# A change to a kernel

A Trainium2 kernel in Tile. Each change is traced through the code before it is run; then its result is given, and at the end why.

## The inputs

From the reference program:

~~~python
D_MODEL = 2048
BATCH = 1
SEQ = 512
DEPTH = 1
N_MIXERS = 3
EPS = 1e-6
GLA_HEADS = 4
GLA_DK = D_MODEL // 2
GLA_DV = D_MODEL
GLA_HK = GLA_DK // GLA_HEADS
GLA_HV = GLA_DV // GLA_HEADS
GLA_RANK = 16
GLA_TAU = 16.0
GLA_CHUNK = 64
GLA_IN = 2 * GLA_DK + 2 * GLA_DV + GLA_RANK
POOL_WINDOWS = (2, 4, 8, 16)
POOL_GROUPS = 4
POOL_GW = D_MODEL // POOL_GROUPS
DIFF_HEADS = 8
DIFF_HD = D_MODEL // DIFF_HEADS // 2
DIFF_VD = 2 * DIFF_HD
Q_BLOCK = 128
REL_BUCKETS = 32
REL_MAX_DIST = 128
FFN_HIDDEN = ((8 * D_MODEL + 3 * 256 - 1) // (3 * 256)) * 256
N_GLA = (DEPTH + 2) // N_MIXERS
N_POOL = (DEPTH + 1) // N_MIXERS
N_DIFF = DEPTH // N_MIXERS
kernel_name = "hybrid_gla_pool_diffattn_trunk"
_drawn_inputs = setup_inputs
def setup_inputs(seed: int = 0) -> dict:
    key = jax.random.key(seed)
    ks = jax.random.split(key, 20)
    D = D_MODEL
    nrm = jax.random.normal
    out_scale = (2 * DEPTH) ** -0.5
    return {
        "x": nrm(ks[0], (BATCH, SEQ, D), jnp.float32),
        "norm_g": 1.0 + 0.02 * nrm(ks[1], (DEPTH, 2, D), jnp.float32),
        "gla_w_in": nrm(ks[2], (N_GLA, D, GLA_IN), jnp.float32) * D ** -0.5,
        "gla_w_a2": nrm(ks[3], (N_GLA, GLA_RANK, GLA_DK), jnp.float32) * GLA_RANK ** -0.5,
        "gla_b_a": 0.1 * nrm(ks[4], (N_GLA, GLA_DK), jnp.float32),
        "gla_g_norm": 1.0 + 0.02 * nrm(ks[5], (N_GLA, GLA_HV), jnp.float32),
        "gla_w_out": nrm(ks[6], (N_GLA, GLA_DV, D), jnp.float32) * GLA_DV ** -0.5 * out_scale,
        "pool_w": nrm(ks[7], (N_POOL, POOL_GROUPS, POOL_GW, POOL_GW), jnp.float32) * POOL_GW ** -0.5,
        "pool_scale": 1.0 + 0.1 * nrm(ks[8], (N_POOL, D), jnp.float32),
        "diff_w_in": nrm(ks[9], (N_DIFF, D, 3 * D), jnp.float32) * D ** -0.5,
        "diff_q_gain": 1.0 + 0.02 * nrm(ks[10], (N_DIFF, DIFF_HD), jnp.float32),
        "diff_k_gain": 1.0 + 0.02 * nrm(ks[11], (N_DIFF, DIFF_HD), jnp.float32),
        "diff_lambda": 0.1 * nrm(ks[12], (N_DIFF, 4, DIFF_HD), jnp.float32),
        "diff_sub_gain": 1.0 + 0.02 * nrm(ks[13], (N_DIFF, DIFF_VD), jnp.float32),
        "diff_w_out": nrm(ks[14], (N_DIFF, D, D), jnp.float32) * D ** -0.5 * out_scale,
        "rel_bias": 0.5 * nrm(ks[15], (REL_BUCKETS, 2 * DIFF_HEADS), jnp.float32),
        "ffn_w_gu": nrm(ks[16], (DEPTH, D, 2 * FFN_HIDDEN), jnp.float32) * D ** -0.5,
        "ffn_w_down": nrm(ks[17], (DEPTH, FFN_HIDDEN, D), jnp.float32) * FFN_HIDDEN ** -0.5 * out_scale,
    }
def setup_inputs(seed=0):
    import zlib
    import numpy as np
    out = dict(_drawn_inputs(seed))
    spreads = {}
    factors = {'norm_g': 2.774, 'gla_b_a': 3.188, 'gla_g_norm': 6.643}
    for name, (base, spread) in spreads.items():
        noise = np.random.default_rng([zlib.crc32(name.encode()), seed]).standard_normal(out[name].shape)
        drawn = base * np.exp(spread * noise) if base else spread * noise
        out[name] = __import__('jax').numpy.asarray(drawn.astype(out[name].dtype))
    for name, factor in factors.items():
        out[name] = (out[name] * factor).astype(out[name].dtype)
    return out
~~~

## The kernel

This version passes the check below.

~~~python
from contextlib import ExitStack
import concourse.bass as bass
import concourse.tile as tile
from concourse import mybir
from concourse._compat import with_exitstack
F32 = mybir.dt.float32
F32R = mybir.dt.float32r
U8 = mybir.dt.uint8
AF = mybir.ActivationFunctionType
ALU = mybir.AluOpType
PSUM = bass.MemoryType.PSUM
P = 128
S = 512
D = 2048
KT = D // P
H = 4
HK = 256
HV = 512
DK = 1024
RANK = 16
FF = 5632
G = 512
EPS = 1e-6
TAU = 16.0
AHEAD = 3
WARM = 12
N_FG = FF // G
DOWN = ((1, (0, 1)), (0, (0, 1, 2)), (1, (2, 3, 4)), (0, (3, 4, 5)), (1, (5, 6, 7)), (0, (6, 7, 8)), (1, (8, 9, 10)), (0, (9, 10)))
LEVELS = (2, 8, 32)
UNITS = {2: 16, 8: 48, 32: 192, 128: 768}
def f32(ap):
    return ap.bitcast(F32)
@with_exitstack
def trunk_kernel(ctx: ExitStack, tc: tile.TileContext, xT, cst, masks, wa2r, w_in, w_out, w_gu, w_down, out):
    nc = tc.nc
    ctx.enter_context(tc.manual_schedule())
    const = ctx.enter_context(tc.tile_pool(name="const", bufs=1))
    wp = ctx.enter_context(tc.tile_pool(name="wp", bufs=3))
    sa = ctx.enter_context(tc.tile_pool(name="sa", bufs=1))
    dram = ctx.enter_context(tc.tile_pool(name="dram", bufs=1, space=bass.MemoryType.DRAM))
    edge = ctx.enter_context(tc.tile_pool(name="edge", bufs=1, side="right"))
    edge.tile([P, 24], F32, name="edge")
    front = ExitStack()
    rawp = front.enter_context(tc.tile_pool(name="rawp", bufs=2, side="right"))
    tmp = front.enter_context(tc.tile_pool(name="tmp", bufs=2, side="right"))
    ob = front.enter_context(tc.tile_pool(name="ob", bufs=1, side="right"))
    ps = ExitStack()
    acc_ps = ps.enter_context(tc.tile_pool(name="acc_ps", bufs=5, space=PSUM))
    mis_ps = ps.enter_context(tc.tile_pool(name="mis_ps", bufs=3, space=PSUM))
    def acc_bank():
        return acc_ps.tile([P, G], F32, tag="acc", name="acc")
    def mis_bank():
        return mis_ps.tile([P, G], F32, tag="mis", name="mis")
    def temp(n=S):
        return tmp.tile([P, S], F32, tag="t", name="t", bufs=4)[:, 0:n]
    queue, side = [], []
    def step(q):
        while q:
            if next(q[0], q) is not q:
                return True
            q.pop(0)
        return False
    def tick():
        a = step(queue)
        return step(side) or a
    def flush():
        while tick():
            pass
    stream = []
    for h in range(H):
        stream += [(w_in, c, (h * HK, DK + h * HK)) for c in range(0, KT, 2)]
        stream += [(w_in, c, (2 * DK + h * HV,)) for c in range(0, KT, 2)]
    for h in range(H):
        stream += [(w_in, c, (2 * DK + D + h * HV,)) for c in range(0, KT, 2)]
    for n in range(4):
        stream += [(w_out, c, (n * G,)) for c in range(0, KT, 2)]
    stream.reverse()
    raws, ahead = [], []
    def fetch(first=False):
        if not stream:
            return
        src, k0, cols = stream.pop()
        raw = rawp.tile([P, 2, G], F32, tag="raw", name="raw")
        w = G // len(cols)
        step = 1 if first else 2
        for c in range(0, 2, step):
            for i, n0 in enumerate(cols):
                nc.sync.dma_start(
                    raw[:, c : c + step, i * w : (i + 1) * w],
                    src[(k0 + c) * P : (k0 + c + step) * P, n0 : n0 + w].rearrange("(c p) f -> p c f", p=P),
                )
        raws.append(raw)
    def split(first=False):
        if not raws:
            return
        raw = raws.pop(0)
        hi = wp.tile([P, 2, G], F32R, tag="hi", name="hi")
        lo = wp.tile([P, 2, G], F32R, tag="lo", name="lo")
        for c in (slice(0, 1), slice(1, 2)) if first else (slice(0, 2),):
            nc.scalar.copy(hi[:, c], raw[:, c])
            nc.vector.tensor_sub(lo[:, c], raw[:, c], f32(hi[:, c]))
        ahead.append((hi, lo))
        fetch()
    def next_w():
        while len(ahead) < AHEAD and raws:
            split()
        return ahead.pop(0)
    def prod3(out, a, b, start, stop):
        (ah, al), (bh, bl) = a, b
        nc.tensor.matmul(out, ah, bh, start=start, stop=False)
        nc.tensor.matmul(out, ah, bl, start=False, stop=False)
        nc.tensor.matmul(out, al, bh, start=False, stop=stop)
    def group(act, nk, by_token=False):
        banks = [acc_bank() for _ in range(4)]
        for c in range(0, nk, 2):
            while len(act) < c + 2:
                assert tick()
            hi, lo = next_w()
            for j in range(4):
                js = slice(j * P, (j + 1) * P)
                for i in range(2):
                    k = c + i
                    xh, xl = act[k]
                    if by_token:
                        prod3(banks[j], (xh[:, js], xl[:, js]), (hi[:, i, :], lo[:, i, :]), k == 0, k == nk - 1)
                    else:
                        prod3(banks[j], (hi[:, i, js], lo[:, i, js]), (xh, xl), k == 0, k == nk - 1)
                if j == 1 or (j == 3 and c < nk - 2):
                    tick()
        return banks
    def rsqrt(src_ps, n, y, temps=None):
        a, t = temps or (temp(y.shape[1]), temp(y.shape[1]))
        nc.vector.tensor_scalar(a, src_ps, 1.0 / n, EPS, ALU.mult, ALU.add)
        nc.scalar.activation(t, a, AF.Ln)
        nc.scalar.activation(y, t, AF.Exp, scale=-0.5)
        nc.vector.tensor_mul(t, y, y)
        nc.vector.tensor_mul(t, t, a)
        nc.vector.tensor_scalar(t, t, -0.5, 1.5, ALU.mult, ALU.add)
        nc.vector.tensor_mul(y, y, t)
    def split_scaled(src, g, hi, lo):
        nc.scalar.activation(hi, src, AF.Copy, scale=g)
        nc.vector.scalar_tensor_tensor(lo, src, g, f32(hi), ALU.mult, ALU.subtract)
    def add_square(dst, src, first):
        if first:
            nc.gpsimd.tensor_mul(dst, src, src)
        else:
            sq = temp()
            nc.scalar.activation(sq, src, AF.Square)
            nc.gpsimd.tensor_add(dst, dst, sq)
    c_sb = const.tile([P, 48 + P], F32, name="c_sb")
    eye = c_sb[:, 48:]
    g1, g2, b_a, g_n = c_sb[:, 0:16], c_sb[:, 16:32], c_sb[:, 32:40], c_sb[:, 40:44]
    R1 = tmp.tile([P, S], F32, tag="R1", name="R1", bufs=1)
    r1c = const.tile([P, 4], F32, name="r1c")
    r2c = const.tile([P, 4], F32, name="r2c")
    ones = const.tile([P, P], F32, name="ones")
    ssq = tmp.tile([P, S], F32, tag="ssq", name="ssq", bufs=1)
    st = [ob.tile([P, 4, S], F32, tag=f"ob{h}", name="xst") for h in range(H)]
    gl_stack = ExitStack()
    gl = gl_stack.enter_context(tc.tile_pool(name="gl", bufs=1))
    wa_raw = gl.tile([P, 1024], F32, tag="k", name="wa_raw")[:, 0 : KT * RANK].rearrange("p (c r) -> p c r", r=RANK)
    w2r = gl.tile([P, DK], F32, tag="q", name="w2r")
    wa = gl.tile([P, KT, 4, 2, RANK], F32R, tag="qt", name="wa")
    mk = gl.tile([P, 3 * S], U8, name="mk")
    w2 = gl.tile([P, DK], F32R, name="w2")
    a_hl = gl.tile([P, S], F32R, name="a_hl")
    xr = [st[c // 4][:, c % 4, :] for c in range(KT)]
    X = []
    def load_x(c, n):
        nc.sync.dma_start(st[c // 4][:, c % 4 : c % 4 + n, :], xT[c * P : (c + n) * P, :].rearrange("(c p) t -> p c t", p=P))
    def take_x(c):
        t = sa.tile([P, 2, S], F32R, tag=f"e{c % 4}{c // 4}", name="x")
        hi, lo = t[:, 0, :], t[:, 1, :]
        split_scaled(xr[c], g1[:, c : c + 1], hi, lo)
        X.append((hi, lo))
    def rms_rows(src, n, dst):
        b = mis_bank()
        nc.tensor.matmul(b, ones, src, start=True, stop=True)
        yield
        rsqrt(b, n, dst)
    nc.scalar.dma_start(st[0][:, 0, :], xT[0:P, :])
    nc.scalar.dma_start(c_sb, cst)
    nc.scalar.preload_act_table_set("natural_log_exp_and_others")
    fetch(first=True)
    nc.scalar.dma_start(st[0][:, 1, :], xT[P : 2 * P, :])
    load_x(2, 2)
    fetch()
    nc.vector.memset(ones, 1.0)
    b = mis_bank()
    for _ in range(WARM):
        nc.tensor.matmul(b[:, 0:P], ones, ones, start=True, stop=True)
    take_x(0)
    split(first=True)
    load_x(4, 2)
    load_x(6, 2)
    for c in (1, 2, 3):
        take_x(c)
    def start():
        for c in range(0, KT, 2):
            if c + 8 < KT:
                load_x(c + 8, 2)
            for k in (c + 4, c + 5):
                if k < KT:
                    take_x(k)
            for k in (c, c + 1) if c < 12 else range(c, KT):
                add_square(ssq, xr[k], k == 0)
            if c in (4, 6, 8):
                i = (c - 4) // 2 * S
                m = temp()
                nc.scalar.dma_start(m, masks[:, i : i + S])
                nc.gpsimd.tensor_copy(mk[:, i : i + S], m)
            if c == 4:
                nc.scalar.dma_start(
                    wa_raw, w_in[:, 2 * DK + 2 * D : 2 * DK + 2 * D + RANK].rearrange("(c p) r -> p c r", p=P)
                )
                nc.scalar.dma_start(w2r, wa2r)
            if c == 8:
                for r in range(4):
                    nc.scalar.copy(wa[:, :, r, 0, :], wa_raw)
                    nc.vector.tensor_sub(wa[:, :, r, 1, :], wa_raw, f32(wa[:, :, r, 0, :]))
            if c == 10:
                nc.scalar.copy(w2, w2r)
                nc.vector.tensor_sub(w2[64:128, :], w2r[64:128, :], f32(w2[64:128, :]))
            yield
            if c < 12:
                yield
            else:
                break
        b = mis_bank()
        for k in range(KT):
            w = wa[:, k].rearrange("p a b r -> p (a b r)")
            nc.tensor.matmul(b, w, X[k][0], start=k == 0, stop=False)
            nc.tensor.matmul(b, w, X[k][1], start=False, stop=k == KT - 1)
        r = mis_bank()
        nc.tensor.matmul(r, ones, ssq, start=True, stop=True)
        c = mis_bank()
        for t in range(4):
            nc.tensor.matmul(c[:, t : t + 1], ssq[:, t * P : (t + 1) * P], ones[:, 0:1], start=True, stop=True)
        yield
        rsqrt(r, D, R1)
        yield
        yield
        at = temp()
        nc.vector.tensor_mul(at, b, R1)
        nc.scalar.copy(a_hl, at)
        for p0 in (32, 96):
            nc.vector.tensor_sub(a_hl[p0 : p0 + 32, :], at[p0 : p0 + 32, :], f32(a_hl[p0 : p0 + 32, :]))
        rsqrt(c[:, 0:4], D, r1c)
        yield
    scored = []
    def project_qk(h):
        banks = group(X, KT)
        while len(scored) < h:
            assert tick()
        q = gl.tile([P, 2, S], F32, tag="q", name="q")
        k = gl.tile([P, 2, S], F32, tag="k", name="k")
        for c in range(2):
            nc.vector.scalar_tensor_tensor(q[:, c, :], banks[c], HK**-0.5, R1, ALU.mult, ALU.mult)
        for c in range(2):
            nc.vector.tensor_mul(k[:, c, :], banks[2 + c], R1)
        tick()
        return q, k
    def project_v(h):
        banks = group(X, KT, by_token=True)
        vh = gl.tile([P, 3, HV], F32R, tag="vh", name="vh")
        v3 = gl.tile([P, HV], F32, tag="v3", name="v3")
        if h < H - 1:
            vl = ob.tile([P, 4, HV], F32R, tag=f"ob{H-1}", name="vl")
        else:
            vl = gl.tile([P, 4, HV], F32R, tag="PX", name="vl")
        for j in range(4):
            r = r1c[:, j : j + 1]
            if j == 3:
                nc.scalar.activation(v3, banks[j], AF.Copy, scale=r)
            else:
                nc.scalar.activation(vh[:, j, :], banks[j], AF.Copy, scale=r)
                nc.vector.scalar_tensor_tensor(vl[:, j, :], banks[j], r, f32(vh[:, j, :]), ALU.mult, ALU.subtract)
        tick()
        return vh, vl, v3
    def log_gate(h):
        if h > 0:
            yield
        PX = gl.tile([P, 2, 2, S], F32, tag="PX", name="PX")
        Pt = PX[:, 0]
        nc.gpsimd.memset(PX[:, 1], 0.0)
        gates.append((Pt, PX[:, 1]))
        bs = []
        for c in range(2):
            d = 2 * h + c
            b = mis_bank()
            nc.tensor.matmul(b, w2[:, d * P : (d + 1) * P], a_hl, start=True, stop=True)
            bs.append(b)
        yield
        us = [temp(), temp()]
        for c, b in enumerate(bs):
            d = 2 * h + c
            nc.scalar.activation(us[c], b, AF.Abs, bias=b_a[:, d : d + 1])
            nc.vector.tensor_scalar(Pt[:, c, :], b, b_a[:, d : d + 1], 0.0, ALU.add, ALU.min)
        for c in range(2):
            nc.scalar.activation(us[c], us[c], AF.Exp, scale=-1.0)
        for c in range(2):
            nc.scalar.activation(us[c], us[c], AF.Ln, bias=1.0)
            nc.vector.tensor_sub(Pt[:, c, :], Pt[:, c, :], us[c])
        yield
    def halves(t, h_):
        v = t.rearrange("p c (b two i) -> p (c b) two i", two=2, i=h_)
        return v[:, :, 0, :], v[:, :, 1, :]
    def scores(h, q, k, sc):
        Pt, Xt = gates[h]
        Sd, Sh, Sl = sc
        nc.gpsimd.memset(Sd, 0.0)
        def advance(h_):
            pl, pu = halves(Pt, h_)
            xl_, _ = halves(Xt, h_)
            n = pl.shape[1]
            tot_u = pu[:, :, h_ - 1 : h_].to_broadcast([P, n, h_])
            tot_l = pl[:, :, h_ - 1 : h_].to_broadcast([P, n, h_])
            nc.gpsimd.tensor_add(xl_, xl_, tot_u)
            nc.vector.tensor_add(pu, pu, tot_l)
        def factors(b):
            n, u = 256 // b, UNITS[b]
            kt = gl.tile([P, 2, S], F32, tag="kt", name="kt")
            qt = gl.tile([P, 2048], F32, tag="qt", name="qt")
            D = qt[:, 0 : n * u].rearrange("p (n u) -> p n u", u=u)
            Pv = Pt.rearrange("p c (n f) -> p (c n) f", f=4 * b)
            qv = q.rearrange("p c (n f) -> p (c n) f", f=4 * b)
            P4 = Pv.rearrange("p n (r i) -> p n r i", i=b)
            nc.scalar.activation(kt, Xt, AF.Exp, scale=1.0 / TAU)
            nc.vector.tensor_add(
                D[:, :, 3 * b : 5 * b].rearrange("p n (r i) -> p n r i", i=b),
                P4[:, :, 2:4, :],
                P4[:, :, 1:3, b - 1 : b].to_broadcast([P, n, 2, b]),
            )
            nc.vector.tensor_add(
                D[:, :, 5 * b : 6 * b], D[:, :, 4 * b : 5 * b], Pv[:, :, 2 * b - 1 : 2 * b].to_broadcast([P, n, b])
            )
            nc.scalar.activation(D[:, :, 0 : 3 * b], Pv[:, :, b : 4 * b], AF.Exp, scale=1.0 / TAU)
            nc.scalar.activation(D[:, :, 3 * b : 6 * b], D[:, :, 3 * b : 6 * b], AF.Exp, scale=1.0 / TAU)
            nc.gpsimd.tensor_mul(kt, kt, k)
            nc.vector.tensor_mul(D[:, :, 0 : 3 * b], D[:, :, 0 : 3 * b], qv[:, :, b : 4 * b])
            nc.vector.tensor_mul(D[:, :, 3 * b : 5 * b], D[:, :, 3 * b : 5 * b], qv[:, :, 2 * b : 4 * b])
            nc.vector.tensor_mul(D[:, :, 5 * b : 6 * b], D[:, :, 5 * b : 6 * b], qv[:, :, 3 * b : 4 * b])
            if b == 2:
                nc.gpsimd.tensor_copy(D[:, :, 12:16], qv[:, :, 1:8:2])
            return kt, qt
        def diagonal():
            e = temp()
            ev = e.rearrange("p (c t) -> p c t", c=2)
            nc.gpsimd.tensor_mul(ev, q[:, :, 0:S:2], k[:, :, 0:S:2])
            nc.gpsimd.tensor_add(e[:, 0:256], e[:, 0:256], e[:, 256:512])
            return e
        def diagonal_take(e):
            b = mis_bank()
            nc.tensor.matmul(b[:, 0:256], ones, e[:, 0:256], start=True, stop=True)
            yield
            nc.vector.copy_predicated(Sd[:, 0:S:2], mk[:, 1280:1536], b[:, 0:256])
        def products(b, kt, qt):
            w = 128 // (4 * b) * UNITS[b]
            out = []
            for gp in range(2):
                bk = mis_bank()
                for g in range(2):
                    gg = 2 * gp + g
                    for c in range(2):
                        o = (4 * c + gg) * w
                        nc.tensor.matmul(
                            bk[:, g * w : (g + 1) * w],
                            kt[:, c, gg * P : (gg + 1) * P],
                            qt[:, o : o + w],
                            start=c == 0,
                            stop=c == 1,
                        )
                out.append(bk[:, 0 : 2 * w])
            return out
        def take(b, out, m0):
            for gp, bk in enumerate(out):
                u = UNITS[b]
                src = bk.rearrange("p (n u) -> p n u", u=u)
                msk = mk[:, m0 : m0 + bk.shape[1]].rearrange("p (n u) -> p n u", u=u)
                dst = Sd[:, gp * 256 : gp * 256 + 256].rearrange("p (n f) -> p n f", f=4 * b)
                parts = [(0, 3, 1), (3, 5, 2), (5, 6, 3)]
                for x0, x1, r in parts:
                    nc.vector.copy_predicated(
                        dst[:, :, r * b : 4 * b], msk[:, :, x0 * b : x1 * b], src[:, :, x0 * b : x1 * b]
                    )
                if b == 2:
                    nc.vector.copy_predicated(dst[:, :, 1:8:2], msk[:, :, 12:16], src[:, :, 12:16])
        OFF = (0, 512, 896)
        advance(1)
        f = factors(2)
        yield
        e = diagonal()
        m0 = 0
        for b in LEVELS:
            advance(b)
            advance(2 * b)
            yield
            yield
            out = products(b, *f)
            yield
            if b == 2:
                side.append(diagonal_take(e))
            f = factors(4 * b)
            take(b, out, m0)
            m0 += out[0].shape[1]
            yield
        for j in range(3):
            nc.scalar.copy(Sh[:, OFF[j] : OFF[j] + P], Sd[:, j * P : (j + 1) * P])
            nc.vector.tensor_sub(
                Sl[:, OFF[j] : OFF[j] + P], Sd[:, j * P : (j + 1) * P], f32(Sh[:, OFF[j] : OFF[j] + P])
            )
        yield
        kt, qt = f
        at = {(0, 1): 0, (1, 2): 1, (2, 3): 2, (0, 2): 3, (1, 3): 4, (0, 3): 5}
        yield
        out = [mis_bank(), mis_bank()]
        spans = [out[0][:, 0:384], out[1][:, 0:256], out[1][:, 256:384]]
        for j in range(3):
            for t in range(j + 1, 4):
                for c in range(2):
                    o = c * 768 + at[j, t] * P
                    nc.tensor.matmul(
                        spans[j][:, (t - j - 1) * P : (t - j) * P],
                        kt[:, c, j * P : (j + 1) * P],
                        qt[:, o : o + P],
                        start=c == 0,
                        stop=c == 1,
                    )
        scored.append(h)
        if h < H - 1:
            side.append(log_gate(h + 1))
        yield
        for j in range(3):
            o = slice(OFF[j] + P, OFF[j] + (4 - j) * P)
            nc.scalar.copy(Sh[:, o], spans[j])
            nc.vector.tensor_sub(Sl[:, o], spans[j], f32(Sh[:, o]))
    def attend(h, v, sc):
        (vh, vl, v3), (Sd, Sh, Sl) = v, sc
        ot = ob.tile([P, 4, G], F32, tag=f"ob{h}", name=f"oT{h}")
        oT.append(ot)
        so = gl.tile([P, S], F32, tag="so", name="so")
        def take(vt, b):
            nc.scalar.activation(oT[h][:, vt, :], b, AF.Copy)
            add_square(so, oT[h][:, vt, :], vt == 0)
        b = None
        for vt in range(4):
            prev, b = b, mis_bank()
            vs = slice(vt * P, (vt + 1) * P)
            for j, o in enumerate((0, 512, 896)):
                r = slice(o, o + (4 - j) * P)
                prod3(b[:, j * P :], (vh[:, j, vs], vl[:, j, vs]), (Sh[:, r], Sl[:, r]), j == 0, False)
            nc.tensor.matmul(b[:, 384:512], v3[:, vs], Sd[:, 384:512], start=False, stop=True)
            if prev is not None:
                take(vt - 1, prev)
            yield
            yield
        take(3, b)
        def finish():
            Rh = gl.tile([P, S], F32, tag="Rh", name="Rh")
            yield
            yield from rms_rows(so, HV, Rh)
            for vt in range(4):
                nc.gpsimd.tensor_mul(oT[h][:, vt, :], oT[h][:, vt, :], Rh)
        side.append(finish())
    queue.append(start())
    gates, oT = [], []
    for h in range(H):
        q, k = project_qk(h)
        if h == 0:
            queue.append(log_gate(h))
        Sc = (
            gl.tile([P, S], F32, tag="Sd", name="Sd"),
            gl.tile([P, 1152], F32R, tag="Sh", name="Sh"),
            gl.tile([P, 1152], F32R, tag="Sl", name="Sl"),
        )
        queue.append(scores(h, q, k, Sc))
        v = project_v(h)
        queue.append(attend(h, v, Sc))
    O = []
    def gate(h, banks):
        rs = []
        for j in range(4):
            rr = temp()
            nc.vector.tensor_mul(rr, banks[j], R1)
            rs.append(rr)
        def rest():
            for j in range(4):
                rr = rs[j]
                nc.scalar.activation(rr, rr, AF.Silu)
                nc.vector.scalar_tensor_tensor(rr, oT[h][:, j, :], g_n[:, j : j + 1], rr, ALU.mult, ALU.mult)
                hi = sbp.tile([P, S], F32R, tag=f"bh{4*h+j}", name="oh")
                lo = sbp.tile([P, S], F32R, tag=f"bl{4*h+j}", name="ol")
                nc.scalar.copy(hi, rr)
                nc.vector.tensor_sub(lo, rr, f32(hi))
                O.append((hi, lo))
                yield
        queue.append(rest())
        tick()
    banks = group(X, KT)
    flush()
    gl_stack.close()
    sb_stack = ExitStack()
    sbp = sb_stack.enter_context(tc.tile_pool(name="sbp", bufs=1, reuse_waits="tile"))
    gate(0, banks)
    for h in range(1, H):
        gate(h, group(X, KT))
    forms = {}
    def quarters(g):
        return g[:, 0:2, 0:256], g[:, 0:2, 256:512], g[:, 2:4, 0:256], g[:, 2:4, 256:512]
    def split_into(f, hi, lo, src):
        if f == "l2":
            nc.scalar.activation(hi, src, AF.Copy, scale=-1.0)
            nc.vector.scalar_tensor_tensor(lo, src, -1.0, f32(hi), ALU.mult, ALU.subtract)
        else:
            nc.scalar.copy(hi, src)
            nc.vector.tensor_sub(lo, src, f32(hi))
    def form_tile(f, n):
        forms[f, n] = t = (sa if f[0] == "e" else late).tile([P, 2, 2, 256], F32R, tag=f"{f}{n}", name="f" + f[0])
        return t
    def split_form(f, n, src):
        t = form_tile(f, n)
        split_into(f, t[:, 0], t[:, 1], src)
    A4 = []
    x1d = [dram.tile([P, 4, S], F32, name=f"x1d{n}") for n in range(4)]
    lated = [dram.tile([P, 4, S], F32, name=f"lated{n}") for n in range(4)]
    def load_residual():
        for n in range(4):
            t = ob.tile([P, 4, S], F32, tag=f"ob{n}", name=f"A{n}")
            for j in range(4):
                k = 4 * n + j
                nc.gpsimd.dma_start(t[:, j, :], xT[k * P : (k + 1) * P, :])
            A4.append(t)
        yield
    queue.append(load_residual())
    ssq2 = [tmp.tile([P, S], F32, tag="ssq", name="ssq2", bufs=1)]
    def early(n, g):
        a11, a21, a12, a22 = quarters(g)
        s1 = temp().rearrange("p (i t) -> p i t", i=2)
        split_form("e0", n, a11)
        yield
        nc.vector.tensor_add(s1, a21, a22)
        split_form("e1", n, s1)
        yield
        nc.vector.tensor_sub(a21, a11, a21)
        nc.vector.tensor_sub(a11, s1, a11)
        split_form("e2", n, a11)
        yield
        split_form("e3", n, a12)
        nc.vector.tensor_sub(a12, a12, a11)
        nc.gpsimd.dma_start(lated[n], g)
    def residual(n, banks):
        t = A4[n]
        for j in range(4):
            nc.vector.tensor_add(t[:, j, :], t[:, j, :], banks[j])
        def squares():
            for j in range(4):
                sq = temp()
                if n == j == 0:
                    nc.gpsimd.tensor_mul(ssq2[0], t[:, j, :], t[:, j, :])
                    continue
                nc.scalar.activation(sq, t[:, j, :], AF.Square)
                if n == j == 3:
                    ssq2.append(sp.tile([P, S], F32, tag="u0", name="ssq2"))
                nc.gpsimd.tensor_add(ssq2[-1], ssq2[0], sq)
                if j % 2:
                    yield
        def rest():
            g = t
            if n == 3:
                g = ob.tile([P, 4, S], F32, tag="ob0", name="G3")
            else:
                nc.gpsimd.dma_start(x1d[n], t)
                yield from squares()
            for j in range(4):
                k = 4 * n + j
                nc.scalar.activation(g[:, j, :], t[:, j, :], AF.Copy, scale=g2[:, k : k + 1])
                if j % 2 and n < 3:
                    yield
            yield from early(n, g)
            if n == 3:
                nc.gpsimd.dma_start(x1d[n], t)
                yield from squares()
        if n < 3:
            queue.append(rest())
            tick()
        return rest
    for n in range(3):
        residual(n, group(O, KT))
    last_banks = group(O, KT)
    while queue:
        tick()
    sb_stack.close()
    ffn = ctx.enter_context(ExitStack())
    rw = ffn.enter_context(tc.tile_pool(name="rw", bufs=1, reuse_waits="tile"))
    sp = ffn.enter_context(tc.tile_pool(name="sp", bufs=1, reuse_waits="tile"))
    groups = [(w_gu, range(4), (fg * G, FF + fg * G)) for fg in range(N_FG)]
    groups += [(w_down, chunks, (2 * p * G, (2 * p + 1) * G)) for p, chunks in DOWN]
    PHASES = (
        ("e0", 0, "x", None),
        ("e1", 0, "y", (0, 1, 0)),
        ("e2", 0, "x", (0, 2, 0)),
        ("l1", 2, "y", (1, 2, 1)),
        ("l0", 1, "x", None),
        ("e3", 2, "z", (0, 0, 2)),
        ("l2", 0, "x", None),
    )
    jobs = [(g, ph, j) for g in range(len(groups)) for ph in range(7) for j in range(len(groups[g][1]))]
    first_of = {}
    for m, (g, ph, j) in enumerate(jobs):
        first_of.setdefault((g, ph), m)
    w_at = {}
    def load(g, blk, j):
        if g >= len(groups) or j >= len(groups[g][1]):
            return
        src, chunks, cols = groups[g]
        slot = min(blk, 2)
        t = rw.tile([P, 2, G], F32, tag=f"r{(slot + g) % 3}{j}", name="raw")
        k0 = 4 * chunks[j] + (2 if blk > 1 else 0)
        n0 = cols[0] if blk in (0, 3) else cols[1]
        nc.sync.dma_start(t, src[k0 * P : (k0 + 2) * P, n0 : n0 + G].rearrange("(c p) f -> p c f", p=P))
        w_at[g, slot, j] = t
    added, split_done = set(), []
    def add_stage(m):
        if m >= len(jobs) or m in added:
            return
        added.add(m)
        g, ph, j = jobs[m]
        if (op := PHASES[ph][3]) is not None:
            to, a, b = (w_at[g, slot, j] for slot in op)
            nc.vector.tensor_sub(to, a, b)
    def split_stage(m):
        if m >= len(jobs):
            return
        g, ph, j = jobs[m]
        raw = w_at[g, PHASES[ph][1], j]
        hi = wp.tile([P, 2, G], F32R, tag="hi", name="hi")
        lo = wp.tile([P, 2, G], F32R, tag="lo", name="lo")
        nc.scalar.copy(hi, raw)
        nc.vector.tensor_sub(lo, raw, f32(hi))
        ahead.append((hi, lo))
        split_done.append(m)
        if ph == 3:
            load(g, 3, j)
        elif ph > 3:
            load(g + 1, ph - 4, j)
            if j == len(groups[g][1]) - 1:
                for k in range(j + 1, 4):
                    load(g + 1, ph - 4, k)
    for blk in range(3):
        for j in range(4):
            load(0, blk, j)
    split_stage(0)
    split_stage(1)
    add_stage(4), add_stage(5)
    split_stage(2)
    last = residual(3, last_banks)()
    ps.close()
    zz_ps = ffn.enter_context(tc.tile_pool(name="zz_ps", bufs=1, space=PSUM, reuse_waits="tile"))
    banks_of = [2, 1, 0]
    def bank(tag, bufs=1):
        return zz_ps.tile([P, G], F32, tag=tag, name="bank", bufs=bufs)
    first_banks = {q: [bank(f"q{pr}{i}") for i in range(2)] for q, pr in (("z", 0), ("y", 1), ("x", 2))}
    def piece(dt=F32):
        return tr.tile([P, S], dt, tag="p", name="piece")
    def half_view(t):
        return t.rearrange("p (i t) -> p i t", i=2)
    due = {}
    def at(m, fn):
        due.setdefault(m, []).append(fn)
    def late_form(f, n, q):
        t = half_view(piece())
        nc.gpsimd.dma_start(t, quarters(lated[n])[q])
        return lambda: split_form(f, n, t)
    def late_load(f, n, q, m):
        at(m, lambda: at(m + 2, late_form(f, n, q)))
    for i, (f, q) in enumerate((("l1", 2), ("l0", 1), ("l2", 3))):
        for n in range(4):
            late_load(f, n, q, (5 + 2 * n, 12 + n, 17 + n)[i])
    def second_norm():
        c = bank("tb", 2)
        for t in range(4):
            nc.tensor.matmul(c[:, t : t + 1], ssq2[-1][:, t * P : (t + 1) * P], ones[:, 0:1], start=True, stop=True)
        z = sp.tile([P, S], F32, tag="u1", name="z")
        rsqrt(c[:, 0:4], D, r2c, (z[:, 0:4], z[:, 8:12]))
    at(8, second_norm)
    hT = [dram.tile([P, 4, S], F32, name=f"hT{fg}") for fg in range(N_FG)]
    sums = [dram.tile([P, 2, 256], F32, name=f"sums{n}") for n in range(2 * N_FG)]
    hF = {(f, c): dram.tile([P, 2, 2, 256], F32, name=f"hF{f}{c}") for c in range(N_FG) for f, _, _, _ in PHASES}
    def take_gate_up(g, ph, XYZ, keep):
        fg = g
        for i in range(2):
            r1, r2 = r2c[:, i : i + 1], r2c[:, 2 + i : 3 + i]
            x, y, z = (XYZ[q][i] if q in XYZ else None for q in "xyz")
            if ph in (0, 1, 2):
                tag = ("s", "v", "u")[ph]
                t = keep[tag, i] = sp.tile([P, S], F32, tag=f"{tag}{i}", name=tag)
                nc.scalar.copy(t, y if ph == 1 else x)
            elif ph == 3:
                nc.vector.tensor_add(keep["u", i], keep["u", i], y)
            elif ph == 4:
                nc.vector.tensor_add(keep["v", i], keep["v", i], x)
            elif ph == 5:
                nc.vector.tensor_add(keep["s", i], keep["s", i], z)
                nc.scalar.activation(keep["s", i], keep["s", i], AF.Silu, scale=r1)
                nc.vector.scalar_tensor_tensor(keep["u", i], keep["u", i], r1, keep["s", i], ALU.mult, ALU.mult)
            else:
                nc.scalar.activation(keep["s", i], x, AF.Silu, scale=r2)
                nc.vector.scalar_tensor_tensor(keep["v", i], keep["v", i], r2, keep["s", i], ALU.mult, ALU.mult)
        if ph == 6:
            m = first_of[g, 6] + len(groups[g][1]) - 1
            def turn(jf):
                b = bank("tb", 2)
                for t, src in enumerate((keep["u", 0], keep["u", 1], keep["v", 0], keep["v", 1])):
                    nc.tensor.transpose(b[:, t * P : (t + 1) * P], src[:, jf * P : (jf + 1) * P], eye)
                p = piece()
                nc.scalar.copy(p, b)
                nc.gpsimd.dma_start(hT[fg][:, jf, :], p)
            for jf in range(4):
                at(m + 3 + jf, lambda jf=jf: turn(jf))
            gap = 3 if fg < N_FG - 1 else 5
            for i, f in enumerate(("e0", "e1", "e2", "l1", "l0", "e3", "l2")):
                at(m + 8 + gap * i, lambda f=f, m=m + 10 + gap * i: at(m, build(f, fg)))
    O = {}
    o_tiles = {}
    def out_block(tt, nb):
        if (tt, nb) not in O:
            pool, tag = {
                (0, 2): (rw, "r03"), (2, 3): (rw, "r13"), (0, 3): (rw, "r23"), (2, 2): (sp, "s"),
                (0, 0): (sp, "v"), (2, 1): (sp, "u"), (0, 1): (ox, "o0"), (2, 0): (ox, "o1"),
            }[tt // 2 * 2, nb]
            if pool is sp:
                O[tt, nb] = sp.tile([P, S], F32, tag=f"{tag}{tt % 2}", name="ob")
            else:
                if tag not in o_tiles:
                    o_tiles[tag] = pool.tile([P, 2, S], F32, tag=tag, name="ob")
                O[tt, nb] = o_tiles[tag][:, tt % 2, :]
        return O[tt, nb]
    def take_down(g, ph, XYZ, keep):
        r = (g - N_FG) // 2
        p = DOWN[g - N_FG][0]
        for half, col, q, part in {
            0: [(0, 0, "x", 0)],
            1: [(1, 1, "y", 0)],
            2: [(0, 1, "x", 0)],
            3: [(0, 1, "y", 1)],
            4: [(1, 1, "x", 1)],
            5: [(0, 0, "z", 1)],
            6: [(1, 0, "x", 2)],
        }[ph]:
            for i in range(2):
                tt, nb = 2 * half + i, 2 * p + col
                o = out_block(tt, nb)
                b = XYZ[q][i]
                if r == 0 and part in (0, 2):
                    nc.scalar.copy(o, b)
                else:
                    nc.vector.tensor_add(o, o, b)
                if g >= len(groups) - 2 and part:
                    nc.sync.dma_start(out[tt * P : (tt + 1) * P, nb * G : (nb + 1) * G], o)
    def build(f, c):
        a11, a21, a12, a22 = quarters(hT[c])
        src = {
            "e0": (a11,), "e1": (a21, a22), "e2": (sums[2 * c], a11), "l1": (a12, sums[2 * c + 1]),
            "l0": (a11, a21), "e3": (a12,), "l2": (a22,),
        }[f]
        ts = []
        for q in src:
            t = piece()
            nc.gpsimd.dma_start(half_view(t), q)
            ts.append(t)
        def rest():
            t = ts[0]
            if f == "e1":
                nc.vector.tensor_add(t, *ts)
                nc.gpsimd.dma_start(sums[2 * c], half_view(t))
            elif len(ts) == 2:
                nc.vector.tensor_sub(t, *ts)
                if f == "e2":
                    nc.gpsimd.dma_start(sums[2 * c + 1], half_view(t))
            hi, lo = piece(F32R), piece(F32R)
            split_into(f, hi, lo, t)
            for i, part in enumerate((hi, lo)):
                nc.gpsimd.dma_start(hF[f, c][:, i], half_view(f32(part)))
        return rest
    def load_form(f, c):
        nc.sync.dma_start(f32(form_tile(f, c % 4)), hF[f, c])
    def plan_loads():
        seen = set()
        for d, (_, chunks) in enumerate(DOWN):
            for i, c in enumerate(c for c in chunks if c not in seen):
                seen.add(c)
                for ph in range(7):
                    at(first_of[N_FG + d - 1, ph] + i + 1, lambda f=PHASES[ph][0], c=c: load_form(f, c))
    def plan_residual():
        def load_turn(n, tt, m):
            t = piece()
            nc.gpsimd.dma_start(t.rearrange("p (j t) -> p j t", j=4), x1d[n][:, :, tt * P : (tt + 1) * P])
            def turn():
                b = bank("tb", 2)
                for j in range(4):
                    nc.tensor.transpose(b[:, j * P : (j + 1) * P], t[:, j * P : (j + 1) * P], eye)
                o = out_block(tt, n)
                nc.vector.tensor_add(o, o, b)
            at(m + 2, turn)
        for n, d in ((2, 2), (3, 3), (0, 4), (1, 5)):
            for tt in range(4):
                m = first_of[N_FG + d, 0] + 5 * tt + 2
                at(m, lambda n=n, tt=tt, m=m: load_turn(n, tt, m))
    plan_loads()
    plan_residual()
    def run_job(m):
        nonlocal XYZ, keep
        g, ph, j = jobs[m]
        f, _, q, _ = PHASES[ph]
        chunks = groups[g][1]
        if j == 0:
            if ph == 0:
                XYZ, keep = dict(first_banks) if g == 0 else {}, {}
            if q not in XYZ:
                pr = banks_of["xyz".index(q)]
                XYZ[q] = [bank(f"q{pr}{i}") for i in range(2)]
        add_stage(m + 3)
        while len(split_done) <= min(m + 2, len(jobs) - 1):
            split_stage(len(split_done))
        hi, lo = ahead.pop(0)
        fm = forms[f, chunks[j] % 4]
        begin = {"x": ph == 0, "y": ph == 1, "z": ph == 5}[q]
        last = j == len(chunks) - 1
        order = [(i, t) for t in range(2) for i in range(2)] if last else [(i, t) for i in range(2) for t in range(2)]
        for i, t in order:
            ts = slice(t * P, (t + 1) * P)
            ah, al = fm[:, 0, i, ts], fm[:, 1, i, ts]
            bh, bl = hi[:, i, :], lo[:, i, :]
            o = XYZ[q][t]
            a, z = j == 0 and i == 0, last and i == 1
            nc.tensor.matmul(o, ah, bh, start=a and begin, stop=False, skip_group_check=True)
            nc.tensor.matmul(o, ah, bl, start=False, stop=False, skip_group_check=True)
            nc.tensor.matmul(o, al, bh, start=False, stop=z, skip_group_check=True)
        if last:
            take = take_gate_up if g < N_FG else take_down
            at(m + 1, lambda XYZ=XYZ, keep=keep: take(g, ph, XYZ, keep))
            if ph == 6:
                banks_of.reverse()
        for fn in due.pop(m, []):
            fn()
    XYZ, keep = {}, {}
    next(last)
    busy = True
    for m in range(len(jobs)):
        run_job(m)
        if busy:
            busy = next(last, last) is not last
            if not busy:
                front.close()
                late = ffn.enter_context(tc.tile_pool(name="late", bufs=1, side="right", reuse_waits="tile"))
                tr = ffn.enter_context(tc.tile_pool(name="tr", bufs=5, side="right", reuse_waits="tile"))
                ox = ffn.enter_context(tc.tile_pool(name="ox", bufs=1, side="right", reuse_waits="tile"))
    for m in sorted(due):
        for fn in due.pop(m):
            fn()
def _masks():
    import numpy as np
    s = np.arange(P)[:, None]
    parts = []
    for b in LEVELS:
        cols = []
        for blk in range(P // (4 * b)):
            for d in (1, 2, 3):
                for r in range(d, 4):
                    cols += [(s // b) == (4 * blk + r - d)] * b
            if b == 2:
                cols += [(s // 2) == (4 * blk + r) for r in range(4)]
        parts += cols * 2
    parts += [s == t for t in range(0, P, 2)] * 4
    return np.ascontiguousarray(np.concatenate(parts, axis=1).astype(np.float32))
def kernel(x, norm_g, gla_w_in, gla_w_a2, gla_b_a, gla_g_norm, gla_w_out, pool_w, pool_scale, diff_w_in,
           diff_q_gain, diff_k_gain, diff_lambda, diff_sub_gain, diff_w_out, rel_bias, ffn_w_gu, ffn_w_down):
    import numpy as np
    import concourse.bacc as bacc
    from concourse.bass_utils import run_bass_kernel_spmd
    def rows(a):
        return np.asarray(a).reshape(-1, P).T
    arrays = {
        "xT": np.asarray(x)[0].T,
        "cst": np.concatenate(
            [rows(norm_g[0, 0]), rows(norm_g[0, 1]), rows(gla_b_a[0]), rows(gla_g_norm[0]), np.zeros((P, 4), np.float32), np.eye(P, dtype=np.float32)],
            axis=1,
        ),
        "masks": _masks(),
        "wa2r": np.tile(np.asarray(gla_w_a2)[0], (8, 1)),
        "w_in": np.asarray(gla_w_in)[0],
        "w_out": np.asarray(gla_w_out)[0],
        "w_gu": np.asarray(ffn_w_gu)[0],
        "w_down": np.asarray(ffn_w_down)[0],
    }
    arrays = {k: np.ascontiguousarray(v) for k, v in arrays.items()}
    nc = bacc.Bacc("TRN2", target_bir_lowering=False, num_devices=1, dynamic_dma_scratch_size=8192)
    args = [
        nc.dram_tensor(n, a.shape, mybir.dt.from_np(a.dtype), kind="ExternalInput").ap() for n, a in arrays.items()
    ]
    out = nc.dram_tensor("out", (S, D), F32, kind="ExternalOutput").ap()
    with tile.TileContext(nc) as tc:
        trunk_kernel(tc, *args, out)
    r = run_bass_kernel_spmd(nc, [arrays], core_ids=[0])
    return np.ascontiguousarray(r.results[0]["out"])[None]
~~~

## The check

Each version is built for the chip and then run in the instruction-level simulator with its race detector on. The run must end, and the outputs must be finite and agree with the reference within bounds. A version can fail by a data race, a semaphore race, a deadlock, NaN or inf, wrong values, a read of memory that it has not written, or a refusal by the build. The simulator fills memory that was never written with NaN and refuses most reads of bytes that still belong to an earlier tile. Tile gives a tile its slot at its first write; tiles of one tag take their slots in the order in which the code first writes them, while other ready work may be reordered; a deadlock over slots is found when the kernel is built. The race detector takes semaphore waits and drains, with what follows from them, as order. Queue order serves between TensorE's matmuls and transposes, except in the row-tile case below; on another engine it does not order a compute instruction's write after an earlier compute instruction's read, whatever the distance. It also counts as data races, when nothing orders them, two engines on one PSUM bank and 32-partition quadrant, reads included; two matmuls from different row tiles of one tiling mode into one bank and quadrant; and two Pool instructions in which different Q7 cores both read or both write the same 16 partitions, the cores being counted from each operand's start partition. A wait on an engine's compute instruction covers its earlier compute instructions. Most reads of SBUF or PSUM bytes last written under another tensor's name are refused, padding included.

## Change 1, to the kernel above

~~~diff
--- before.py
+++ after.py
@@ -660,22 +660,32 @@
     def bank(tag, bufs=1):
         return zz_ps.tile([P, G], F32, tag=tag, name="bank", bufs=bufs)
     first_banks = {q: [bank(f"q{pr}{i}") for i in range(2)] for q, pr in (("z", 0), ("y", 1), ("x", 2))}
-    def piece(dt=F32):
-        return tr.tile([P, S], dt, tag="p", name="piece")
-    def half_view(t):
-        return t.rearrange("p (i t) -> p i t", i=2)
+    def piece():
+        return tr.tile([P, S], F32, tag="p", name="piece")
     due = {}
     def at(m, fn):
         due.setdefault(m, []).append(fn)
-    def late_form(f, n, q):
-        t = half_view(piece())
-        nc.gpsimd.dma_start(t, quarters(lated[n])[q])
-        return lambda: split_form(f, n, t)
-    def late_load(f, n, q, m):
-        at(m, lambda: at(m + 2, late_form(f, n, q)))
-    for i, (f, q) in enumerate((("l1", 2), ("l0", 1), ("l2", 3))):
-        for n in range(4):
-            late_load(f, n, q, (5 + 2 * n, 12 + n, 17 + n)[i])
+    def late_forms():
+        quarter = {"l1": 2, "l0": 1, "l2": 3}
+        for m, when, pool, tag, ns in (
+            (5, 7, "tr", "h", (("l1", 0), ("l1", 1), ("l1", 2))),
+            (5, 10, "tr", "p", (("l1", 3),)),
+            (6, 11, "ox", "o0", (("l0", 0), ("l0", 1))),
+            (7, 13, "ox", "o1", (("l0", 2), ("l0", 3))),
+            (11, 16, "tr", "h", (("l2", 0), ("l2", 1), ("l2", 2))),
+            (12, 19, "tr", "p", (("l2", 3),)),
+        ):
+            def load(when=when, pool=pool, tag=tag, ns=ns):
+                if tag == "p":
+                    t = piece().rearrange("p (i t) -> p i t", i=2)
+                else:
+                    t = (tr if pool == "tr" else ox).tile([P, 7 if tag == "h" else 4, 256], F32, tag=tag, name="late")
+                for i, (f, n) in enumerate(ns):
+                    v = t[:, 2 * i : 2 * i + 2, :]
+                    nc.gpsimd.dma_start(v, quarters(lated[n])[quarter[f]])
+                    at(when + i, lambda f=f, n=n, v=v: split_form(f, n, v))
+            at(m, load)
+    late_forms()
     def second_norm():
         c = bank("tb", 2)
         for t in range(4):
@@ -683,9 +693,45 @@
         z = sp.tile([P, S], F32, tag="u1", name="z")
         rsqrt(c[:, 0:4], D, r2c, (z[:, 0:4], z[:, 8:12]))
     at(8, second_norm)
-    hT = [dram.tile([P, 4, S], F32, name=f"hT{fg}") for fg in range(N_FG)]
-    sums = [dram.tile([P, 2, 256], F32, name=f"sums{n}") for n in range(2 * N_FG)]
-    hF = {(f, c): dram.tile([P, 2, 2, 256], F32, name=f"hF{f}{c}") for c in range(N_FG) for f, _, _, _ in PHASES}
+    MADE = ("e0", "e3", "l2", "e1", "e2", "l0", "l1")
+    hF = [dram.tile([P, 7, 2, 2, 256], F32, name=f"hF{c}") for c in range(N_FG)]
+    def make_forms(c, i, keep, m):
+        b1, b2 = bank("tb", 2), bank("tb", 2)
+        for b, src in ((b1, "u"), (b2, "v")):
+            for half in range(2):
+                f0 = (2 * half + i) * P
+                for t in range(2):
+                    o = (2 * half + t) * P
+                    nc.tensor.transpose(b[:, o : o + P], keep[src, t][:, f0 : f0 + P], eye)
+        a1 = b1.rearrange("p (k t) -> p k t", k=2)
+        a2 = b2.rearrange("p (k t) -> p k t", k=2)
+        hi = tr.tile([P, 7, 256], F32R, tag="h", name="hh")
+        lo = ox.tile([P, 4, 256], F32R, tag="o1", name="hl")
+        sm = ox.tile([P, 4, 256], F32, tag="o0", name="hs")
+        sl = sm.bitcast(F32R)
+        def store(part, f0, n, t):
+            nc.gpsimd.dma_start(hF[c][:, f0 : f0 + n, part, i, :], f32(t))
+        def one():
+            nc.scalar.copy(hi[:, 0:2], a1)
+            nc.scalar.activation(hi[:, 2], a2[:, 1], AF.Copy, scale=-1.0)
+            nc.scalar.copy(sm[:, 0], a2[:, 0])
+            nc.vector.tensor_sub(lo[:, 0:2], a1, f32(hi[:, 0:2]))
+            nc.vector.scalar_tensor_tensor(lo[:, 2], a2[:, 1], -1.0, f32(hi[:, 2]), ALU.mult, ALU.subtract)
+        def two():
+            store(0, 0, 3, hi[:, 0:3])
+            store(1, 0, 3, lo[:, 0:3])
+            nc.vector.tensor_sub(sm[:, 2], a1[:, 0], sm[:, 0])
+            nc.vector.tensor_add(sm[:, 0], sm[:, 0], a2[:, 1])
+            nc.vector.tensor_sub(sm[:, 1], sm[:, 0], a1[:, 0])
+            nc.vector.tensor_sub(sm[:, 3], a1[:, 1], sm[:, 1])
+        def three():
+            nc.scalar.copy(hi[:, 3:7], sm)
+            nc.vector.tensor_sub(sl, sm, f32(hi[:, 3:7]))
+        def four():
+            store(0, 3, 4, hi[:, 3:7])
+            store(1, 3, 4, sl)
+        for k, fn in enumerate((one, two, three, four)):
+            at(m + 1 + k, fn)
     def take_gate_up(g, ph, XYZ, keep):
         fg = g
         for i in range(2):
@@ -708,18 +754,8 @@
                 nc.vector.scalar_tensor_tensor(keep["v", i], keep["v", i], r2, keep["s", i], ALU.mult, ALU.mult)
         if ph == 6:
             m = first_of[g, 6] + len(groups[g][1]) - 1
-            def turn(jf):
-                b = bank("tb", 2)
-                for t, src in enumerate((keep["u", 0], keep["u", 1], keep["v", 0], keep["v", 1])):
-                    nc.tensor.transpose(b[:, t * P : (t + 1) * P], src[:, jf * P : (jf + 1) * P], eye)
-                p = piece()
-                nc.scalar.copy(p, b)
-                nc.gpsimd.dma_start(hT[fg][:, jf, :], p)
-            for jf in range(4):
-                at(m + 3 + jf, lambda jf=jf: turn(jf))
-            gap = 3 if fg < N_FG - 1 else 5
-            for i, f in enumerate(("e0", "e1", "e2", "l1", "l0", "e3", "l2")):
-                at(m + 8 + gap * i, lambda f=f, m=m + 10 + gap * i: at(m, build(f, fg)))
+            for i, b in enumerate((m + 2, m + 8 if fg < N_FG - 1 else m + 13)):
+                at(b, lambda i=i, b=b: make_forms(fg, i, keep, b))
     O = {}
     o_tiles = {}
     def out_block(tt, nb):
@@ -757,33 +793,8 @@
                     nc.vector.tensor_add(o, o, b)
                 if g >= len(groups) - 2 and part:
                     nc.sync.dma_start(out[tt * P : (tt + 1) * P, nb * G : (nb + 1) * G], o)
-    def build(f, c):
-        a11, a21, a12, a22 = quarters(hT[c])
-        src = {
-            "e0": (a11,), "e1": (a21, a22), "e2": (sums[2 * c], a11), "l1": (a12, sums[2 * c + 1]),
-            "l0": (a11, a21), "e3": (a12,), "l2": (a22,),
-        }[f]
-        ts = []
-        for q in src:
-            t = piece()
-            nc.gpsimd.dma_start(half_view(t), q)
-            ts.append(t)
-        def rest():
-            t = ts[0]
-            if f == "e1":
-                nc.vector.tensor_add(t, *ts)
-                nc.gpsimd.dma_start(sums[2 * c], half_view(t))
-            elif len(ts) == 2:
-                nc.vector.tensor_sub(t, *ts)
-                if f == "e2":
-                    nc.gpsimd.dma_start(sums[2 * c + 1], half_view(t))
-            hi, lo = piece(F32R), piece(F32R)
-            split_into(f, hi, lo, t)
-            for i, part in enumerate((hi, lo)):
-                nc.gpsimd.dma_start(hF[f, c][:, i], half_view(f32(part)))
-        return rest
     def load_form(f, c):
-        nc.sync.dma_start(f32(form_tile(f, c % 4)), hF[f, c])
+        nc.sync.dma_start(f32(form_tile(f, c % 4)), hF[c][:, MADE.index(f)])
     def plan_loads():
         seen = set()
         for d, (_, chunks) in enumerate(DOWN):
~~~

### Trace

1. The hunks, in order.
 - Hunk 1: `piece` loses its dtype argument and `half_view` goes. `late_form`/`late_load` become `late_forms`, which uses tags `h` and `p` in pool `tr` and `o0` and `o1` in pool `ox`, with loads at jobs 5 to 12 and splits at jobs 7 to 19.
 - Hunk 2: the DRAM tiles `hT` and `sums` go. `hF` becomes one `[P, 7, 2, 2, 256]` tile per chunk. `make_forms` is new: it takes two `tb` banks, an `h` tile of 7x256, and `o1` and `o0` tiles of 4x256.
 - Hunk 3: the `turn`/`build` schedule is replaced by `make_forms` at m+2 and at m+8 (m+13 for the last chunk).
 - Hunk 4: `build` goes, and `load_form` reads `hF[c][:, MADE.index(f)]`.

2. Do `tr` and `ox` exist at job 5? `last` is advanced once before the loop. For n == 3, `early` yields three times and `squares` twice. The advance before the loop takes yield 1, jobs 0 to 3 take yields 2 to 5, and job 4 exhausts the generator. The pools are therefore created at the end of `run_job(4)`'s iteration, and job 5's callbacks find the names. This closes.

3. Does `make_forms` address the quarters correctly? For i=0, bank `b1` receives `keep["u", t]` feature blocks `f0` = 0 and 256, at columns `(2*half+t)*P` = 0, 128, 256, 384. So `a1[:, 0]` is a11 block 0 and `a1[:, 1]` is a12 block 2. For i=1, `f0` is 128 and 384. `b2` gives a21 and a22 in the same way. The removed `hT` held u,u,v,v along tokens and jf along dim 1, so `quarters` names the same data. Layout closes.

4. Are the seven forms right? `hi[:, 0:2]` holds e0 and e3, and `hi[:, 2]` = -a22 is l2. Then `sm[:, 2]` = a11-a21 (l0), `sm[:, 0]` = a21+a22 (e1), `sm[:, 1]` = e1-a11 (e2), `sm[:, 3]` = a12-e2 (l1). Copied to `hi[:, 3:7]`, these land as e1, e2, l0, l1, which matches `MADE` indices 3 to 6. The old `build` computed the same expressions.

5. Operand legality. Each VectorE instruction in `one` and `two` has one PSUM input: `a1` with `f32(hi)`, `a2[:, 1]` with `sm`, and so on. The Trainium skill's PSUM page allows at most one PSUM tensor input, so this holds. GpSimd only issues DMAs from SBUF. `tensor_sub(sl, sm, ...)` writes each element over the one it read, and the skill's VectorE page gives `tensor_tensor` no 2-port mode, so no half-tensor reordering arises. The unused `lo[:, 3]` is never read, because `store(1, 0, 3, lo[:, 0:3])` takes three.

6. Slots over time, on the PSUM side. Pool `zz_ps` has six `q` banks and two `tb` banks, eight in all. `make_forms` fills both `tb` banks at b, and the last readers are traced in `two` at b+2. The next pair comes 6 jobs later, or 11 for the last chunk. No `tb` tile of the same chunk is asked for before those readers are traced. Closes.

7. Slots over time, on the SBUF side. `o0` is written by the late forms at job 6 and read at 11 and 12; the `o1` late tile is written at 7 and read at 13 and 14. The first `make_forms` comes after job 27 (28 jobs in group 0), later than all of them. Within `make_forms`, the `o0` and `o1` reads end in `four` at b+4, before the next at b+6. Closes.

8. Space is the remaining question: which pool holds tag `h`, and with how many slots? The tile calls are `tr.tile([P, 7, 256], F32R, tag="h", name="hh")` and, in `late_forms`, `(tr if pool == "tr" else ox).tile([P, 7 if tag == "h" else 4, 256], ...)`. Neither gives `bufs`. The pool is made in the unchanged tail as `tc.tile_pool(name="tr", bufs=5, side="right", reuse_waits="tile")`. So `h` takes five slots of 7*256*4 = 7168 bytes, 35840 bytes per partition, beside five `p` slots of 2048.

9. The total in bytes per partition, with every pool open in the feed-forward part:
 - `const`: 704 + 32 + 32 + 512 = 1280 (padded to 32).
 - `edge`: 96.
 - `wp`: 2 tags x 3 x 4096 = 24576.
 - `sa`: 16 tags x 4096 = 65536.
 - `rw`: 12 tags x 4096 = 49152.
 - `sp`: 6 tags x 2048 = 12288.
 - `late`: 12 tags x 4096 = 49152.
 - `ox`: 2 x 4096 = 8192.
 - `tr` before: 5 x 2048 = 10240.
 The sum before is 220512. The skill's SBUF page gives 224 KiB active, which is 229376 bytes, less the DMA scratch. With `dynamic_dma_scratch_size=8192` that leaves 221184, so the passing version fits with 672 bytes to spare. The agreement supports the tally.

10. The sum after adds 35840 and gives 256352. That exceeds 221184 by 35168 and exceeds even the bare 229376 of active memory. Could another pool have been closed by then? `gl_stack`, `sb_stack` and `front` are already left out of the list. `wp`, `sa`, `rw` and `sp` are all in use while `tr` is open: `rw` feeds `split_stage`, and `sa` holds the e-forms through `form_tile`.

11. Could lazy slots save it? There are two `h` tiles in `late_forms` and 22 from `make_forms` (11 chunks x 2), and the pool line gives their tag five slots. Even one `h` slot beside five `p` slots makes 220512 + 7168 = 227680, still over 221184. `p` itself still has 18 tiles (two late ones, sixteen in `load_turn`), and its five slots remain. `late`'s tags `l0`, `l1`, `l2` for n = 0 to 3 are all written by the late forms, so that pool does not shrink either.

12. `load_form` for the shapes: `hF[c][:, MADE.index(f)]` is `[P, 2, 2, 256]`, equal to `form_tile`. Each `store` writes `[P, n, 256]` into dims form, fixed part, fixed i; together the two i passes write all 28 blocks of 256. No gap.

13. Weighing. The arithmetic of the forms, the PSUM banks and the operand rules close. The SBUF demand does not: tag `h` inherits `bufs=5` from a pool line that the change leaves alone, and the demand passes the physical partition size. This is independent of schedule and is met while the kernel is built, before any simulation. The forecast is a refusal for lack of space.

Verdict before the run: the build refuses it (chance of passing: 4 in 100).

### Result

The version was refused by the build.

~~~text
ValueError: Not enough space for pool "tr" with 45 kb per partition, max_allocated=0 in MemoryType.SB. There was 18.5 kb per partition left
  Pool allocated at kernel.py:867
  line 914, in kernel: trunk_kernel(tc, *args, out)
~~~

## Trying a fix

Steps 8 to 10 found this: the message's 45 kb is step 8's 35840 plus 10240 bytes, against 18.5 kb left, which must also hold `ox`'s 8192. New tag `h` set it off. One slot per tag is required; two `p` slots would not fit.

~~~diff
--- before.py
+++ after.py
@@ -865,5 +865,5 @@
                 front.close()
                 late = ffn.enter_context(tc.tile_pool(name="late", bufs=1, side="right", reuse_waits="tile"))
-                tr = ffn.enter_context(tc.tile_pool(name="tr", bufs=5, side="right", reuse_waits="tile"))
+                tr = ffn.enter_context(tc.tile_pool(name="tr", bufs=1, side="right", reuse_waits="tile"))
                 ox = ffn.enter_context(tc.tile_pool(name="ox", bufs=1, side="right", reuse_waits="tile"))
     for m in sorted(due):
~~~

`tr` needs 7168 + 2048 = 9216 bytes; with `ox` that is 17408 of about 18944. The risk is a slot deadlock. Late `h` splits end at job 9 before the load at 11, and `p` at 10 before 12. `make_forms` first writes `h` at b+1 and stores it by b+4, before b+7. `load_turn` reads `p` two jobs after its load, with loads at least five apart. A fault hidden behind the refusal remains possible. Chance of passing: 88 in 100.

The patched version passed the check.

The pass confirms that `tr` with one slot per tag fits beside `ox`, and that slot sharing neither deadlocks nor spoils the values in the simulator; the patched version was not run on a chip. The patch cures the fault: the excess demand is gone. It gives up the overlap of successive `h` tiles and of successive `p` tiles, and keeps the change's forms and stores.

## Why change 1 failed

The rule comes from the code together with the message: a tag in a pool takes `bufs` slots unless its tile call gives its own, and a pool that does not fit in what is left is refused.

In the passing kernel the same pool line was harmless because `p` was the only tag in `tr`, whose five small slots fitted together with `ox`.

On a chip. The build refuses this version, so no program exists and nothing reaches a chip.

The trace in hindsight. The forecast was right, and by the true cause. Step 8 decided it: `h` inherits five slots from an untouched pool line. Steps 9 and 10 supplied the arithmetic.

Two numbers are off if the message's figure is exact. Step 9 says the earlier version fits "with 672 bytes to spare". Its tally without `tr` and `ox` is 202080, which leaves 19104 bytes, or 18.66 kb. The message prints 18.5 kb, which gives 512 spare. Step 10's excess of 35168 bytes is then 35328. The verdict stands either way.

Steps 3 to 7 and 12 cleared the form layout, operands, PSUM banks and slot turnover. The patched version, which differs in the pool line alone, passed and bears them out as far as the check goes.

To carry over. When a change adds a tile tag to an existing pool, multiply the new tile's bytes per partition by its `bufs`, which is the pool line's unless the tile call gives its own, and add that to every pool open at the same time. A pool line sized for one small tag can be far too generous for a larger one.
